# A change to a kernel

A Trainium2 kernel in raw Bass. Each change is traced through the code before it is run; then its result is given, and at the end why.

## The inputs

From the reference program:

~~~python
D_MODEL = 1024
BATCH = 1
SEQ = 256
DEPTH = 2
N_META = 16
BLOCK = 128
SSD_HEADS = 8
SSD_HEAD_DIM = 64
SSD_D = SSD_HEADS * SSD_HEAD_DIM
SSD_GROUPS = 2
SSD_STATE = 64
SSD_CONV = 4
SSD_CONV_DIM = SSD_D + 2 * SSD_GROUPS * SSD_STATE
FOX_HEADS = 4
FOX_HEAD_DIM = 64
FOX_D = FOX_HEADS * FOX_HEAD_DIM
MLA_HEADS = 4
MLA_Q_LORA = 256
MLA_KV_LORA = 128
MLA_NOPE = 64
MLA_ROPE = 32
MLA_V = 64
MLA_D = MLA_HEADS * MLA_V
ROPE_THETA = 10000.0
D_MIX = SSD_D + FOX_D + MLA_D
IN_SIZES = [SSD_D, SSD_CONV_DIM, SSD_HEADS,
            FOX_D, FOX_D, FOX_D, FOX_HEADS,
            MLA_Q_LORA, MLA_KV_LORA, MLA_ROPE]
N_IN = sum(IN_SIZES)
IN_SPLITS = [int(s) for s in np.cumsum(IN_SIZES)[:-1]]
D_FF = 2816
ALPHA = (2 * DEPTH) ** 0.25
BETA = (8 * DEPTH) ** -0.25
EPS = 1e-5
POOL_WIDTH = D_MODEL // 4
FOURIER_WIDTH = D_MODEL // 4
ATTN_WIDTH = D_MODEL // 2
POOL_WINDOWS = (2, 4, 8, 16)
N_POOL_GROUPS = len(POOL_WINDOWS)
POOL_GROUP_DIM = POOL_WIDTH // N_POOL_GROUPS
def setup_inputs(seed=0):
    out = dict(first_inputs(seed))
    for name, value in second_inputs(seed + 1).items():
        if name != "x":
            out[name + "_2"] = value
    return out
def setup_inputs(seed=0):
    import zlib
    import numpy as np
    out = dict(_drawn_inputs(seed))
    spreads = {}
    factors = {'conv_b': 3.887,
     'd_skip': 8.0,
     'ssd_norm_g': 5.646,
     'mla_q_norm_g': 8.0,
     'mla_kv_norm_g': 8.0,
     'lam_k1_2': 5.152,
     'lam_k2_2': 8.0}
    for name, (base, spread) in spreads.items():
        noise = np.random.default_rng([zlib.crc32(name.encode()), seed]).standard_normal(out[name].shape)
        drawn = base * np.exp(spread * noise) if base else spread * noise
        out[name] = __import__('jax').numpy.asarray(drawn.astype(out[name].dtype))
    for name, factor in factors.items():
        out[name] = (out[name] * factor).astype(out[name].dtype)
    return out
~~~

## The kernel

This version passes the check below. Parts that the changes do not touch are left out, as marked.

~~~python
from collections import namedtuple
from contextlib import ExitStack
import numpy as np
import concourse.bass as bass
from concourse import mybir
F32 = mybir.dt.float32
F32R = mybir.dt.float32r
ALU = mybir.AluOpType
ACT = mybir.ActivationFunctionType
AX_X = mybir.AxisListType.X
P = 128
D = 1024
# ... lines 13 to 15 left out
N_META = 16
T1 = SEQ + N_META
# ... lines 18 to 51 left out
QTILES = [(0, N_META), (N_META, P), (N_META + P, P)]
OUT_T = [T1, T2]
Q_FIRST = [0, 1]
RESID_BLOCK = 12
QUERY_BLOCKS = (*FQ, *range(Z0, Z0 + 4))
def first_token(l, i):
    return N_META * Q_FIRST[l] if i in QUERY_BLOCKS else 0
KEYS = [t + n for t, n in QTILES]
S_COL = [0, KEYS[0], KEYS[0] + KEYS[1]]
S_W = sum(KEYS)
PT_K1, PT_META, PT_END1, PT_END2, PT_W = 2 * P, 3 * P, 3 * P + N_META, 3 * P + N_META + 48, 4 * P
# ... lines 63 to 84 left out
for _name, _w in (("ident", 128), ("onesD", 128), ("ones256", 128), ("ones128", 128), ("eps1", 1), ("eps2", 1), ("one", 1),
# ... lines 86 to 94 left out
def shape_constants():
    c = np.zeros((P, CONSTS_W), np.float32)
    def put(name, a, rows=slice(0, P)):
        a = np.asarray(a, np.float64).astype(np.float32)
        c[rows, CC[name]:CC[name] + a.shape[1]] = a
    put("ident", np.eye(P))
# ... lines 101 to 108 left out
    put("rep", np.tile(np.eye(32), (1, 4)), slice(0, 32))
    put("reprot", np.tile(r32, (1, 4)), slice(0, 32))
# ... lines 111 to 117 left out
        for pair in range(4):
            sel[row + pair, pair] = 1.0
        for pair in range(2):
# ... lines 121 to 154 left out
        self.sem, self.per_layer, self.start = sem, per_layer, start
    def at(self, layer, n):
        return layer * self.per_layer + (n + self.start)
def build(nc, hidden0, w_up, w_down, w_in1, w_out1, w_in2, w_out2, prm1, prm2, consts, out):
    with ExitStack() as ctx:
# ... lines 160 to 163 left out
        def signal(name, per_layer, start=0):
            return Signal(sem(name), per_layer, start)
# ... lines 166 to 198 left out
        ps = ctx.enter_context(nc.psum_tensor("ps", [P, 8, 512], F32))
# ... lines 200 to 210 left out
        def con(name, w=128, rows=slice(0, P)):
            return cst[rows, CC[name]:CC[name] + w]
        def par(table, name, k=0, w=1, rows=slice(0, P)):
# ... lines 214 to 252 left out
        ident = con("ident")
# ... lines 254 to 301 left out
        normed = sem("normed")
        out_ready = sem("out_ready")
        h_ready = sem("h_ready")
        h_scaled = sem("h_scaled")
        spread = sem("spread")
        rows_copied = sem("rows_copied")
        xh_ready = sem("xh_ready")
        CREDIT, START = 2, 1
        NH = FOX_HEADS + MLA_HEADS
        PAIRS = NH // 2
        conv_seed = signal("conv_seed", 6)
        conv_done = signal("conv_done", 1)
        xc_ready = signal("xc_ready", 1)
        proj_scaled = signal("proj_scaled", IN1)
        proj_ready = signal("proj_ready", IN1)
        rows_u = signal("rows_u", 1)
        rows_ln = signal("rows_ln", 1)
        rows_ready = signal("rows_ready", 1)
        mla_sq = signal("mla_sq", 1)
        mla_sum = signal("mla_sum", 1)
        mla_ss = signal("mla_ss", 1)
        mla_rstd = signal("mla_rstd", 1)
        cqn_ready = signal("cqn_ready", 1)
        kr_raw = signal("kr_raw", 1)
        kr_ready = signal("kr_ready", 1)
        uq_done = signal("uq_done", 1)
        ukv_done = signal("ukv_done", 1)
        qn_ready = signal("qn_ready", 1)
        kv_ready = signal("kv_ready", 1)
        qrot_done = signal("qrot_done", 1)
        qr_ready = signal("qr_ready", 1)
        vf_t = signal("vf_t", 2)
        vf_ready = signal("vf_ready", 2)
        o_copied = signal("o_copied", 3)
        xs_t = signal("xs_t", 3)
        tok_ready = signal("tok_ready", 3)
        rows_t = signal("rows_t", 1)
        tokrow_ready = signal("tokrow_ready", 1)
        g_ready = signal("g_ready", 1)
        g_masked = signal("g_masked", 1)
        decay = signal("decay", 4)
        ssd_w = signal("ssd_w", 4)
        y_ready = signal("y_ready", 4)
        y_taken = signal("y_taken", 4)
        yz_ready = signal("yz_ready", 4)
        sqy_ready = signal("sqy_ready", 2)
        yss_ready = signal("yss_ready", 1)
        yrstd_ready = signal("yrstd_ready", 1)
        ssd_cat = signal("ssd_cat", 4)
        s_ready = signal("s_ready", PAIRS)
        nm_ready = signal("nm_ready", NH)
        exp_done = signal("exp_done", NH)
# ... lines 354 to 359 stand in the diff
        folded = signal("folded", 1)
        pq_done = signal("pq_done", 1)
        pq_ready = signal("pq_ready", 1)
        uv_done = signal("uv_done", 1)
        cosine_ready = signal("cosine_ready", 1)
        f2_ready = signal("f2_ready", 1)
        f3_done = signal("f3_done", 1)
        a_t = signal("a_t", 1)
        a_tok = signal("a_tok", 1)
        pm_done = signal("pm_done", 1)
        pm_ready = signal("pm_ready", 1)
        py_done = signal("py_done", 1)
        v_t = signal("v_t", ATT_HEADS)
        v_ready = signal("v_ready", ATT_HEADS)
        lam_dot = signal("lam_dot", 1)
        lam_exp = signal("lam_exp", 1)
        s2_ready = signal("s2_ready", ATT_HEADS)
        nm2_ready = signal("nm2_ready", 4 * ATT_HEADS)
        exp2_done = signal("exp2_done", ATT_HEADS)
        a2_ready = signal("a2_ready", ATT_HEADS)
        t2_ready = signal("t2_ready", ATT_HEADS)
        at2_ready = signal("at2_ready", ATT_HEADS)
        o2_ready = signal("o2_ready", ATT_HEADS)
        o2_sq = signal("o2_sq", ATT_HEADS)
        o2_ss = signal("o2_ss", 2)
        o2_rstd = signal("o2_rstd", 3)
        att_cat = signal("att_cat", ATT_HEADS)
        cat2_hi = signal("cat2_hi", KD)
        xc = take(6, T1)
        xtok = take(3, 512)
        tok_cum = take(3, 64)
        tok_dt = take(3, 64)
        vfox = take(3, 256)
        vmla = take(3, 256)
        cqn = take(3, T1)
        qn = take(2, T1)
        qr = take(T1)
        kn = take(2, T1)
        kr = take(T1)
        qraw = take(T1)
        row_u = take(T1)
        row_l = take(T1)
        row_sp = take(T1)
        row_cum = take(T1)
        prob = take(4, S_W)
        ptr = take(2, PT_W)
        rot_t = prob.rearrange("p a w -> p (a w)")[:, 3 * T1:5 * T1].rearrange("p (a t) -> p a t", a=2)
        lat_sq = prob.rearrange("p a w -> p (a w)")[:, 0:3 * T1].rearrange("p (a t) -> p a t", a=3)
        ssd_sq = (silu, prod)
        decays = cst[:, CC_FIRST:CC_FIRST + SSD_HEADS * S_W].rearrange("p (h w) -> p h w", h=SSD_HEADS)
        gmask = cst[:, CC_FIRST + SSD_HEADS * S_W:CC_FIRST + (SSD_HEADS + 2) * S_W].rearrange("p (g w) -> p g w", g=2)
        assert CC_FIRST + (SSD_HEADS + 2) * S_W <= CC_W
# ... lines 412 to 433 left out
        ROWS = slice(ROW0, P)
        head_rows = lambda hh: slice(64 * (hh % 2), 64 * (hh % 2) + 64)
# ... lines 436 to 452 left out
        IN_BANKS, PAIR_BANK, T_BANK = 3, 3, 5
# ... lines 454 to 509 left out
        def _(pe):
            mm = nc.tensor.matmul
            tr = nc.tensor.transpose
# ... lines 513 to 536 left out
            def first_pair(turn, event, bank, T, xs=None, before={}, order=range(KD), ready=x_ready):
                xa, xb = xs or x_of(T)
                pe.wait_ge(lo_done, turn * 4 + 2)
                for n, k in enumerate(order):
# ... lines 541 to 543 left out
                    for u in range(2):
                        high, low = (narrow_at(w, TIGHT, 0, u)[:, k, :] for w in (w_hi, w_lo))
                        last = three(ps[:, bank + u, 0:T], high, low, xa[:, k, 0:T], xb[:, k, 0:T],
# ... lines 547 to 684 left out
            def mixer1(l, turn0, event):
# ... lines 686 to 700 left out
                def rotary_key():
                    pe.wait_ge(proj_ready.sem, proj_ready.at(l, MISC + 1))
                    krope = pj[0:ROPE, MISC, :]
                    mm(ps[:, 3, 0:T1], con("rep", rows=slice(0, ROPE)), krope, start=True, stop=True)
                    mm(ps[:, 4, 0:T1], con("reprot", rows=slice(0, ROPE)), krope, start=True, stop=True)\
                        .then_inc(kr_raw.sem, 1)
                def token_rows():
                    pe.wait_ge(rows_ready.sem, rows_ready.at(l, 1))
                    for i, (t, n) in enumerate(TILES):
                        for r, src in enumerate((row_cum, row_sp)):
                            c = (2 * i + r) * 64
                            last = tr(ps[0:n, 7, c:c + 64], src[ROWS, t:t + n], ident[ROWS, ROWS])
# ... lines 713 to 737 left out
                def token_inputs():
                    pe.wait_ge(xc_ready.sem, xc_ready.at(l, 1))
                    pe.wait_ge(qr_ready.sem, qr_ready.at(l, 1))
                    for i, (t, n) in enumerate(TILES):
                        for c in range(4):
                            last = tr(ps[0:n, X_BANK[i], P * c:P * c + P], xc[:, c, t:t + n], ident)
                        last.then_inc(xs_t.sem, 1)
                def ssd_g():
                    pe.wait_ge(tok_ready.sem, tok_ready.at(l, 2))
                    for i, (t, n) in enumerate(TILES):
                        for g in range(2):
                            rows = slice(64 * g, 64 * g + 64)
                            last = mm(ps[0:n, T_BANK + g, TRI[i]:TRI[i] + TRI_W[i]], xc[rows, 4, t:t + n], xc[rows, 5, t:T1],
                                      start=True, stop=True)
                    last.then_inc(g_ready.sem, 1)
                def ssd_y(c):
# ... lines 754 to 757 left out
                    if c == 2:
                        pe.wait_ge(proj_scaled.sem, proj_scaled.at(l, 18))
                        pe.wait_ge(pt_ready.sem, pt_ready.at(l, 3))
# ... lines 761 to 778 left out
                def fox_values(c):
                    pe.wait_ge(proj_ready.sem, proj_ready.at(l, FV[c] + 1))
                    if c == 0:
                        pe.wait_ge(tok_ready.sem, tok_ready.at(l, 3))
                    else:
                        pe.wait_ge(o_copied.sem, o_copied.at(l, 3))
                    for i, (t, n) in enumerate(TILES):
                        last = tr(ps[0:n, V_BANK, P * i:P * i + P], pj[:, FV[c], t:t + n], ident)
                    last.then_inc(vf_t.sem, 1)
                def att_s(pair):
                    if pair == 0:
                        pe.wait_ge(kr_ready.sem, kr_ready.at(l, 1))
                        pe.wait_ge(qr_ready.sem, qr_ready.at(l, 1))
                    else:
                        pe.wait_ge(nm_ready.sem, nm_ready.at(l, 2 * pair))
                    fox, half = pair % 2 == 1, pair // 2
                    if fox:
                        pe.wait_ge(proj_ready.sem, proj_ready.at(l, FK[half] + 1))
                    heads = (2 * pair, 2 * pair + 1)
                    order = (2, 1, 0)[:3 - Q_FIRST[l]]
                    def dst(i, e):
                        return ps[0:QTILES[i][1], PAIR_BANK + e, S_COL[i]:S_COL[i] + KEYS[i]]
                    for i in order:
                        (t, n), kw = QTILES[i], KEYS[i]
                        for e, n_ in enumerate(heads):
                            hr = head_rows(n_)
                            if fox:
                                q, k = pj[hr, FQ[half], t:t + n], pj[hr, FK[half], 0:kw]
                            else:
                                q, k = qn[hr, half, t:t + n], kn[hr, half, 0:kw]
                            mm(dst(i, e), q, k, start=i == 2, stop=False)
                    for i in order[::-1]:
                        (t, n), kw = QTILES[i], KEYS[i]
                        for e, n_ in enumerate(heads):
                            if not fox:
                                r0 = ROPE * (2 * half + e)
                                q, k = qr[r0:r0 + ROPE, t:t + n], kr[r0:r0 + ROPE, 0:kw]
                            else:
                                rr = slice(ROW_GROUP[e], ROW_GROUP[e] + 32)
                                c0 = P * (4 + half)
                                q, k = con("sel", 6 * P)[rr, c0:c0 + n], row_cum[rr, 0:kw]
                            last = mm(dst(i, e), q, k, start=False, stop=i == 2)
                    last.then_inc(s_ready.sem, 1)
                def att_t(pair):
                    pe.wait_ge(p_ready.sem, p_ready.at(l, pair + 1))
                    if pair == 0:
                        pe.wait_ge(g_masked.sem, g_masked.at(l, 1))
                    else:
                        pe.wait_ge(pt_ready.sem, pt_ready.at(l, pair))
                    ends = slice(64, P)
                    c1, c2 = S_COL[1], S_COL[2]
                    for e in range(2):
                        bank, p = T_BANK + e, prob[:, (2 * pair + e) % 4, :]
# ... lines 832 to 841 stand in the diff
                def att_o(pair):
                    pe.wait_ge(pt_ready.sem, pt_ready.at(l, pair + 1))
                    if pair == 0:
                        pe.wait_ge(vf_ready.sem, vf_ready.at(l, 1))
                    elif pair < 3:
                        pe.wait_ge(o_copied.sem, o_copied.at(l, pair))
                    else:
                        pe.wait_ge(vf_ready.sem, vf_ready.at(l, 2))
                    v, half = vfox if pair % 2 else vmla, pair // 2
                    heads = [(ps[64 * e:64 * e + 64, O_BANK[pair], :], ptr[:, e, :],
                              slice(HD * (2 * half + e), HD * (2 * half + e) + HD)) for e in range(2)]
                    t1, t2 = QTILES[1][0], QTILES[2][0]
                    for o, p, hd in heads:
                        mm(o[:, t1:T1], v[:, 0, hd], p[:, 0:2 * P], start=True, stop=False)
                    for o, p, hd in heads:
                        mm(o[:, t2:T1], v[:, 1, hd], p[:, PT_K1:PT_K1 + P], start=False, stop=False)
                    for o, p, hd in heads:
                        mm(o[:, t2 - N_META:t2], v[0:N_META, 1, hd], p[0:N_META, PT_END1 + 48:PT_END1 + 64],
                           start=False, stop=False)
                    for o, p, hd in heads:
                        last = mm(o[:, T1 - N_META:T1], v[0:N_META, 2, hd], p[0:N_META, PT_W - N_META:PT_W],
                                  start=False, stop=True)
                    if Q_FIRST[l] == 0:
                        for o, p, hd in heads:
                            last = mm(o[:, 0:N_META], v[0:N_META, 0, hd], p[0:N_META, PT_META:PT_END1], start=True, stop=True)
                    last.then_inc(o_ready.sem, 1)
                first_pair(turn0, event, 0, N1, None,
                           {3: lambda: mean(l * 3, T1), 5: lambda: level_variance(l * 3, T1)})
                blocks(2, 4)
                rotary_key()
                latent_sums()
                block(5)
                token_rows()
                block(6)
                up_queries()
                block(7)
                block(8)
                up_keys_values()
                block(9)
                block(10)
                rotate_queries()
                block(11)
                att_s(0)
                block(12)
                att_s(1)
                block(13)
                token_inputs()
                block(14)
                ssd_g()
                att_s(2)
                block(15)
                att_t(0)
                fox_values(0)
                block(16)
                att_o(0)
                att_t(1)
                att_s(3)
# ... lines 899 to 910 left out
            def mixer2(l, turn0, event, norm):
# ... lines 912 to 922 left out
                def token_sums():
                    pe.wait_ge(pq_ready.sem, pq_ready.at(l, 1))
                    for e, (name, bank) in enumerate((("cs", 6), ("ss", 7))):
                        for b in range(2):
                            last = mm(ps[:, bank, HALF * b:HALF * (b + 1)], pq[:, 2 * e + b, :], con(name, HALF),
# ... lines 928 to 937 left out
                def a_transposes():
                    pe.wait_ge(proj2_ready.sem, proj2_ready.at(l, IN2))
                    pe.wait_ge(v_ready.sem, v_ready.at(l, ATT_HEADS))
                    for b in range(2):
                        for i in range(2):
                            c = 256 * b + P * i
                            last = tr(ps[:, 7, c:c + P], pj[:, A0 + b, P * i:P * i + P], ident)
# ... lines 945 to 973 left out
                def v_transposes(hh):
# ... lines 975 to 977 left out
                    for i in range(2):
                        c = 256 * (hh % 2) + P * i
                        last = tr(ps[:, 7, c:c + P], pj[:, V[hh], P * i:P * i + P], ident)
                    last.then_inc(v_t.sem, 1)
                def att_t(hh):
# ... lines 983 to 985 left out
                    for i in range(2):
                        for k in range(2):
                            c = 256 * k + P * i
                            last = tr(ps[:, T2_BANK, c:c + P], attn[:, hh % 2, i, P * k:P * k + P], ident)
# ... lines 990 to 1084 left out
        def _(act):
            fn = nc.scalar.activation
            def hi_unit(j, u, width, place=TIGHT):
                if width == W_NARROW:
                    fn(narrow_at(w_hi, place, j, u), narrow_raw(j, u), ACT.Copy).then_inc(hi_done, 1)
                else:
                    c = slice(u * width, (u + 1) * width)
                    fn(w_hi[:, j, c], raw[:, j, c], ACT.Copy).then_inc(hi_done, 1)
# ... lines 1093 to 1112 left out
            def first_cast(it, j, T):
                act.wait_ge(first_products, it * 2 + j + 1)
                f = slice(it * 2 + j, it * 2 + j + 1)
                src = pj[:, j:j + 1, 0:T] if it == 0 else prod[:, j:j + 1, 0:T]
                fn(hid_of(T)[0][:, f, 0:T], src, ACT.Copy).then_inc(first_casts, 1)
# ... lines 1118 to 1204 left out
            def plain_columns(gain, bias, T):
                plain_hi, _ = plain_of(T)
                for n, name in enumerate((bias, gain)):
                    fn(plain_hi[:, :, T + n:T + n + 1], plain_par(name, 0, KD).rearrange("p (k a) -> p k a", a=1), ACT.Copy)
# ... lines 1209 to 1246 left out
            def level_norm(norm, next_turn, T):
                act.wait_ge(mean_ready, norm + 1)
                fn(neg_mean[:, 0:T], ps[:, 6, 0:T], ACT.Copy, scale=-1.0)
# ... lines 1250 to 1255 left out
            def level_up(q, turn0, level, T):
# ... lines 1257 to 1260 left out
                def pair(it, j, width):
# ... lines 1262 to 1271 left out
                    f = slice(f, f + 1) if isinstance(f, int) else bass.ds(f, 1)
                    fn(hid_of(T)[0][:, f, 0:T], prod[:, j:j + 1, 0:T], ACT.Copy).then_inc(cast_done, 1)
# ... lines 1274 to 1283 left out
            def before_mixer_down(turn0, norm, T):
                for m in range(KD):
                    last = m == KD - 1
                    split_next(turn0 + m // 2, m % 2, W_NARROW if last else W_WIDE)
                    if last:
                        for n, name in enumerate(("ln1b", "ln1g")):
                            fn(x_hi[:, :, T + n:T + n + 1], par(P1, name, 0, KD).rearrange("p (k a) -> p k a", a=1), ACT.Copy)
# ... lines 1291 to 1297 left out
            def crossing_norm(norm, next_turn, T):
                act.wait_ge(mean_ready, norm + 1)
                fn(neg_mean[:, 0:T], ps[:, 6, 0:T], ACT.Copy, scale=-1.0).then_inc(mean_negated, 1)
# ... lines 1301 to 1356 left out
            def mixer1(l, turn0):
                def weights(unit):
                    hi_next(turn0 * 4 + unit, BESIDE_274 if unit < IN1 else TIGHT)
# ... lines 1360 to 1366 left out
                    act.drain()
                    fn(row_l[ROWS, :], row_l[ROWS, :], ACT.Exp, scale=-1.0)
                    fn(acoef[ROWS, :], par(P1, "alog", rows=ROWS), ACT.Exp)
                    act.drain()
                    fn(row_l[ROWS, :], row_l[ROWS, :], ACT.Ln, bias=con("one", 1, ROWS)).then_inc(rows_ln.sem, 1)
                def latent_squares():
                    act.drain()
                    fn(lat_sq, pj[:, CKV:CKV + 3, :], ACT.Square).then_inc(mla_sq.sem, 1)
                def latent_rstd():
                    act.wait_ge(mla_ss.sem, mla_ss.at(l, 1))
                    fn(std[:, :, :], ps[:, 5:7, 0:T1], ACT.Ln, bias=con("eps1", 1))
                    act.drain()
                    fn(std[:, :, :], std[:, :, :], ACT.Exp, scale=-0.5).then_inc(mla_rstd.sem, 1)
                def seed(c):
                    act.drain()
                    fn(xc[:, c, :], pj[:, XBC0 + c, :], ACT.Identity, bias=par(P1, "convb", c),
                       scale=par(P1, "convw", CONV * c + CONV - 1)).then_inc(conv_seed.sem, 1)
                def queries():
                    act.wait_ge(uq_done.sem, uq_done.at(l, 1))
                    m0 = first_token(l, FQ[0])
                    fn(qn[:, :, m0:T1], ps[:, 5:7, m0:T1], ACT.Copy)
                    fn(qraw[:, m0:T1], ps[:, 7, m0:T1], ACT.Copy).then_inc(qn_ready.sem, 1)
                def silus():
                    act.drain()
                    act.wait_ge(conv_done.sem, conv_done.at(l, 1))
                    fn(xc, xc, ACT.Silu).then_inc(xc_ready.sem, 1)
                    load_log_exp()
                def gates():
                    for i in range(Z0, Z0 + 4):
                        act.wait_ge(proj_scaled.sem, proj_scaled.at(l, i + 1))
                        kept_tokens = pj[:, i, first_token(l, i):T1]
                        fn(kept_tokens, kept_tokens, ACT.Silu, bias=wblk[:, i:i + 1]).then_inc(proj_ready.sem, 1)
                    load_log_exp()
                def decay_pair(pair):
                    if pair == 0:
                        act.wait_ge(tokrow_ready.sem, tokrow_ready.at(l, 1))
                        act.wait_ge(spread, (l + 1) * 16 * len(TILES))
                    for e in range(2):
                        for i, (t, n) in enumerate(TILES):
                            d = decays[0:n, 2 * pair + e, TRI[i]:TRI[i] + TRI_W[i]]
                            fn(d, d, ACT.Relu, bias=tok_cum[0:n, i, 32 * e + pair:32 * e + pair + 1], scale=-1.0)
                    act.drain()
                    both = decays[:, 2 * pair:2 * pair + 2, :]
                    fn(both, both, ACT.Exp, scale=-1.0).then_inc(decay.sem, 1)
                def exps(n_):
                    act.wait_ge(nm_ready.sem, nm_ready.at(l, n_ + 1))
                    s = n_ % 4
                    for i, (t, n) in list(enumerate(QTILES))[Q_FIRST[l]:]:
                        p = prob[0:n, s, S_COL[i]:S_COL[i] + KEYS[i]]
                        last = fn(p, p, ACT.Exp, bias=nmax1[0:n, s, i:i + 1], scale=-1.0, accum_out=asum1[0:n, s, i:i + 1])
                    last.then_inc(exp_done.sem, 1)
                def pt_copy(pair):
# ... lines 1419 to 1427 stand in the diff
                    else:
                        act.wait_ge(o_ready.sem, o_ready.at(l, pair + 1))
                    T = OUT_T[l]
                    src = cqn[:, pair, T1 - T:T1] if pair < 3 else ps[:, O_BANK[pair], T1 - T:T1]
                    fn(cat1(T)[0][:, O_SLOT[pair], 0:T], src, ACT.Copy).then_inc(cat_hi.sem, 1)
                def ssd_squares(g):
                    act.wait_ge(yz_ready.sem, yz_ready.at(l, 2 * g + 2))
                    fn(ssd_sq[g][:], xc[:, 2 * g:2 * g + 2, :], ACT.Square).then_inc(sqy_ready.sem, 1)
                def ssd_rstd():
                    act.wait_ge(yss_ready.sem, yss_ready.at(l, 1))
                    for g in range(2):
                        fn(std[:, g, :], ps[:, YSS_BANK[g], 0:T1], ACT.Ln, bias=con("eps1", 1))
                    act.drain()
                    fn(std[:, :, :], std[:, :, :], ACT.Exp, scale=-0.5).then_inc(yrstd_ready.sem, 1)
                def residual(*chunks):
                    for k in chunks:
                        act.wait_ge(h_scaled, l * KD + (k + 1))
                        fn(h[:, k, :], h[:, k, :], ACT.Identity, scale=par(P1, "ln1g", k), bias=par(P1, "ln1b", k))\
                            .then_inc(h_ready, 1)
                def ssd_high(c):
                    act.wait_ge(ssd_cat.sem, ssd_cat.at(l, c + 1))
                    fn(cat1(OUT_T[l])[0][:, SSD_SLOT + c, 0:OUT_T[l]], pj[:, c, T1 - OUT_T[l]:T1], ACT.Copy).then_inc(cat_hi.sem, 1)
                weights(4)
                bias(0)
                bias(1)
                weights(5)
                bias(2)
                rows()
                weights(6)
                bias(3)
                latent_squares()
                weights(7)
                bias(4)
                seed(0)
                latent_rstd()
                weights(8)
                bias(5)
                seed(1)
                weights(9)
                bias(6)
                seed(2)
                queries()
                weights(10)
                bias(7)
                seed(3)
                weights(11)
                bias(8)
                seed(4)
                decay_pair(0)
                weights(12)
                bias(9)
                seed(5)
# ... lines 1480 to 1528 left out
            def mixer2(l, turn0):
                def weights(unit):
                    turn, j, u = turn0 + unit // 4, (unit // 2) % 2, unit % 2
                    act.wait_ge(raw_landed[j], turn * 16 + 16)
                    act.wait_ge(unit_used, turn0 * 4 + (unit - 3 + START))
                    hi_unit(j, u, W_NARROW)
                def halves(bank):
                    return ps[:, bank, :].rearrange("p (a t) -> p a t", a=2)
# ... lines 1537 to 1539 left out
                def f_tokens():
                    act.wait_ge(pq_done.sem, pq_done.at(l, 1))
                    fn(first_row, ps[:, 6, 510:512], ACT.Copy)
                    fn(pq, ps[:, 5, :].rearrange("p (e d) -> p e d", e=4), ACT.Copy).then_inc(pq_ready.sem, 1)
# ... lines 1544 to 1549 left out
                def fourier_high():
                    act.wait_ge(f3_done.sem, f3_done.at(l, 1))
                    fn(cat_hi2[:, 2:4, :], halves(6), ACT.Copy).then_inc(cat2_hi.sem, 2)
                def a_tokens():
                    act.wait_ge(a_t.sem, a_t.at(l, 1))
                    fn(atok, halves(7), ACT.Copy).then_inc(a_tok.sem, 1)
                def window_means():
                    act.wait_ge(pm_done.sem, pm_done.at(l, 1))
                    fn(poolm, halves(5), ACT.Copy).then_inc(pm_ready.sem, 1)
# ... lines 1559 to 1570 left out
                def v_tokens(hh):
                    act.wait_ge(v_t.sem, v_t.at(l, hh + 1))
                    c = 256 * (hh % 2)
                    fn(vtok[:, :, P * hh:P * hh + P], ps[:, 7, c:c + 256].rearrange("p (i d) -> p i d", i=2), ACT.Copy)\
                        .then_inc(v_ready.sem, 1)
                def at_copy(hh):
# ... lines 1577 to 1579 left out
                    fn(attn_t[:, hh % 2, :, :], halves(T2_BANK), ACT.Copy).then_inc(at2_ready.sem, 1)
# ... lines 1581 to 1591 left out
                def att_high(hh):
                    act.wait_ge(att_cat.sem, att_cat.at(l, hh + 1))
                    fn(cat_hi2[:, 4 + hh, :], pj[:, Q[hh], 0:T2], ACT.Copy).then_inc(cat2_hi.sem, 1)
# ... lines 1595 to 1640 left out
            def opening(landed, k0, k1, done, pieces):
                act.wait_ge(landed, 16)
                for u in range(2):
                    fn(first_part(w_hi, u, k0, k1), first_part(raw, u, k0, k1), ACT.Copy).then_inc(done, 1)
                for i in pieces:
                    act.wait_ge(h_in[i], 16)
                    for k in range(*H_PIECES[i]):
                        fn(x1_hi[:, k, 0:T1], h[:, k, :], ACT.Copy).then_inc(xh_first, 1)
# ... lines 1649 to 1695 left out
        def _(dve):
# ... lines 1697 to 1700 left out
            def lo_unit(turn, j, u, width, place=TIGHT):
# ... lines 1702 to 1704 left out
                else:
                    c = slice(u * width, (u + 1) * width)
# ... lines 1707 to 1712 left out
            def up(q, turn0, T, *last_waits, crossing=False, place=TIGHT):
# ... lines 1714 to 1728 left out
                def low_product(it, j):
                    f = slice(it * 2 + j, it * 2 + j + 1)
# ... lines 1731 to 1733 left out
                def give(it, j):
# ... lines 1735 to 1739 left out
                    f = slice(f, f + 1) if isinstance(f, int) else bass.ds(f, 1)
# ... lines 1741 to 1792 left out
            def resid(alpha, m, bank, T):
                c = slice(m, m + 1) if isinstance(m, int) else bass.ds(m, 1)
                dst = h[:, c, T1 - T:T1]
                v.scalar_tensor_tensor(out=dst, in0=dst, scalar=alpha, in1=ps[:, bank:bank + 1, 0:T],
                                       op0=ALU.mult, op1=ALU.add).then_inc(resid_ready, 1)
            def plain_columns(level, gain, bias, T):
                plain_hi, plain_lo = plain_of(T)
                dve.wait_ge(plain_high_done, level * KD + 1)
                for n, name in enumerate((bias, gain)):
                    c = slice(T + n, T + n + 1)
# ... lines 1803 to 1860 left out
            def level_up(q, turn0, level, T):
                ha, hb = hid_of(T)
                def pair(it, j, width):
# ... lines 1864 to 1890 left out
                    f = slice(f, f + 1) if isinstance(f, int) else bass.ds(f, 1)
# ... lines 1892 to 1943 left out
            def before_mixer_down(l, turn0, T, gains=None, offsets=None):
                for m in range(KD):
# ... lines 1946 to 1955 left out
                    if last:
                        dve.wait_ge(xh_ready, l * KD + 1)
                        for n, name in enumerate(("ln1b", "ln1g")):
                            col = slice(T + n, T + n + 1)
# ... lines 1960 to 2051 left out
            def mixer1(l, turn0):
# ... lines 2053 to 2072 left out
                def rotate(dst, plain, bank, ready, m):
                    v.tensor_tensor(rot_t[:, 0, m:T1], plain[:, m:T1], con("cos", T1)[:, m:T1], ALU.mult)
                    v.tensor_tensor(rot_t[:, 1, m:T1], ps[:, bank, m:T1], con("sin", T1)[:, m:T1], ALU.mult)
# ... lines 2076 to 2123 left out
                def weights(unit):
                    lo_next(turn0 * 4 + unit, BESIDE_274 if unit < IN1 else TIGHT)
                def masked_g():
                    dve.wait_ge(g_ready.sem, g_ready.at(l, 1))
                    full, rest = slice(0, TRI[2]), slice(TRI[2], S_W)
                    tri = con("tri", S_W)
                    for g in range(2):
                        v.tensor_tensor(gmask[:, g, full], ps[:, T_BANK + g, full], tri[:, full], ALU.mult)
                        last = v.tensor_tensor(gmask[0:16, g, rest], ps[0:16, T_BANK + g, rest], tri[0:16, rest], ALU.mult)
                    last.then_inc(g_masked.sem, 1)
                    dve.drain()
                def ssd_weights(pair):
                    dve.wait_ge(decay.sem, decay.at(l, pair + 1))
                    g = pair // 2
                    full, rest = slice(0, TRI[2]), slice(TRI[2], S_W)
                    heads = slice(2 * pair, 2 * pair + 2)
                    v.tensor_tensor(decays[:, heads, full], decays[:, heads, full],
                                    gmask[:, g:g + 1, full].broadcast_to([P, 2, TRI[2]]), ALU.mult)
                    v.tensor_tensor(decays[0:16, heads, rest], decays[0:16, heads, rest],
                                    gmask[0:16, g:g + 1, rest].broadcast_to([16, 2, 16]), ALU.mult).then_inc(ssd_w.sem, 1)
                def skip(c):
                    dve.wait_ge(y_ready.sem, y_ready.at(l, c + 1))
                    v.scalar_tensor_tensor(out=xc[:, c, :], in0=xc[:, c, :], scalar=par(P1, "dskip", c),
                                           in1=ps[:, Y_BANK[c], 0:T1], op0=ALU.mult, op1=ALU.add).then_inc(y_taken.sem, 1)
                def gate(c):
                    dve.drain()
                    dve.wait_ge(proj_ready.sem, proj_ready.at(l, Z0 + 4))
                    m = first_token(l, Z0)
                    v.tensor_tensor(xc[:, c, m:T1], xc[:, c, m:T1], pj[:, Z0 + c, m:T1], ALU.mult).then_inc(yz_ready.sem, 1)
                def fox_values(c):
                    dve.wait_ge(vf_t.sem, vf_t.at(l, c + 1))
                    v.tensor_copy(vfox[:, 0:2, P * c:P * c + P], ps[:, V_BANK, 0:2 * P].rearrange("p (a b) -> p a b", a=2))
                    v.tensor_copy(vfox[0:16, 2, P * c:P * c + P], ps[0:16, V_BANK, 2 * P:3 * P]).then_inc(vf_ready.sem, 1)
                def output(pair):
                    dve.wait_ge(o_ready.sem, o_ready.at(l, pair + 1))
                    v.tensor_copy(cqn[:, pair, :], ps[:, O_BANK[pair], 0:T1]).then_inc(o_copied.sem, 1)
                def maxima(n_):
                    dve.wait_ge(s_ready.sem, s_ready.at(l, n_ // 2 + 1))
                    if n_ >= 4:
                        dve.wait_ge(t_ready.sem, t_ready.at(l, n_ // 2 - 1))
                    s = n_ % 4
                    for i, (t, n) in list(enumerate(QTILES))[Q_FIRST[l]:]:
                        c = slice(S_COL[i], S_COL[i] + KEYS[i])
                        last = v.tensor_tensor_reduce(out=prob[0:n, s, c], in0=ps[0:n, PAIR_BANK + n_ % 2, c],
                                                      in1=con("after", S_W)[0:n, c],
                                                      scale=-(FOX_SCALE if n_ // 2 % 2 else MLA_SCALE), scalar=3.0e38,
                                                      op0=ALU.add, op1=ALU.min, accum_out=nmax1[0:n, s, i:i + 1])
                    last.then_inc(nm_ready.sem, 1)
                def normalise(n_):
                    dve.wait_ge(exp_done.sem, exp_done.at(l, n_ + 1))
                    s = n_ % 4
                    v.reciprocal(rsum1[:, s, 0:3], asum1[:, s, 0:3])
                    dve.drain()
                    for i, (t, n) in list(enumerate(QTILES))[Q_FIRST[l]:]:
                        p = prob[0:n, s, S_COL[i]:S_COL[i] + KEYS[i]]
# ... lines 2179 to 2184 stand in the diff
                    src = cqn[:, pair, T1 - T:T1] if pair < 3 else ps[:, O_BANK[pair], T1 - T:T1]
                    v.tensor_tensor(cat1(T)[1][:, k, 0:T], src, cat1(T)[0][:, k, 0:T].bitcast(F32), ALU.subtract).then_inc(x_ready, 1)
                def ssd_low(c):
                    dve.wait_ge(cat_hi.sem, cat_hi.at(l, SSD_SLOT + c + 1))
                    T, k = OUT_T[l], SSD_SLOT + c
                    v.tensor_tensor(cat1(T)[1][:, k, 0:T], pj[:, c, T1 - T:T1], cat1(T)[0][:, k, 0:T].bitcast(F32), ALU.subtract)\
                        .then_inc(x_ready, 1)
                def ssd_norm(c):
                    v.scalar_tensor_tensor(out=pj[:, c, :], in0=xc[:, c, :], scalar=par(P1, "ssdg", c),
                                           in1=std[:, c // 2, :], op0=ALU.mult, op1=ALU.mult).then_inc(ssd_cat.sem, 1)
                scale(0)
                scale(1)
                weights(4)
                row_arguments()
                scale(2)
                weights(5)
                scale(3)
                weights(6)
                row_sums()
                scale(4)
                weights(7)
                rotary_key()
                scale(5)
                latents()
                token_rows()
                weights(8)
                convolution(0)
                scale(6)
                convolution(1)
                weights(9)
                scale(7)
                convolution(2)
                weights(10)
                scale(8)
                weights(11)
                convolution(3)
                keys_values()
                scale(9)
                weights(12)
                convolution(4)
                scale(10)
                rotary_queries()
                weights(13)
                convolution(5)
                scale(11)
                maxima(0)
                maxima(1)
                weights(14)
                scale(12)
                weights(15)
                maxima(2)
                maxima(3)
                scale(13)
                token_inputs(0)
                token_inputs(1)
                token_inputs(2)
                weights(16)
                normalise(0)
                normalise(1)
                scale(14)
                weights(17)
                masked_g()
                normalise(2)
                normalise(3)
                scale(15)
                weights(18)
                fox_values(0)
                maxima(4)
                maxima(5)
                scale(16)
                weights(19)
                output(0)
                maxima(6)
                maxima(7)
                normalise(4)
                normalise(5)
                scale(17)
                weights(20)
                output(1)
                for pair in range(4):
                    ssd_weights(pair)
                scale(18)
                weights(21)
                output(2)
                skip(0)
                skip(1)
                gate(0)
                skip(2)
                gate(1)
                skip(3)
                gate(2)
                gate(3)
                normalise(6)
                normalise(7)
                scale(19)
                o_low(0)
# ... lines 2281 to 2286 stand in the diff
                ssd_low(0)
                ssd_norm(2)
# ... lines 2289 to 2297 stand in the diff
                    v.tensor_tensor(prod[:, 0, 0:128], par(P2, "lamq", 0, 128), par(P2, "lamk", 0, 128), ALU.mult)
                    dve.drain()
                    v.reduce_sum(lam_s, prod[:, 0, 0:128].rearrange("p (a b) -> p a b", a=2), AX_X)\
                        .then_inc(lam_dot.sem, 1)
                    v.tensor_scalar(g_lam, par(P2, "headg", 0, 4), par(P2, "onemlam"), None, ALU.mult)
                def lambda_sum():
                    dve.wait_ge(lam_exp.sem, lam_exp.at(l, 1))
                    v.tensor_scalar(neg_lam, lam_e[:, 1:2], lam_e[:, 0:1], par(P2, "laminit"), ALU.subtract, ALU.subtract)
                def mirrored_sums():
                    dve.wait_ge(cosine_ready.sem, cosine_ready.at(l, 1))
                    sine = ps[:, 7, 0:2 * HALF].rearrange("p (a s) -> p a s", a=2)
                    v.tensor_tensor(y4[:, :, 0:HALF], cosine, sine, ALU.add)
                    v.tensor_tensor(y4[:, :, T2 - 1:HALF - 1:-1], cosine[:, :, 1:HALF - 1], sine[:, :, 1:HALF - 1], ALU.subtract)\
                        .then_inc(f2_ready.sem, 1)
                def fourier_low():
                    dve.wait_ge(cat2_hi.sem, cat2_hi.at(l, 2))
                    v.tensor_tensor(cat_lo2[:, 2:4, :], ps[:, 6, :].rearrange("p (a t) -> p a t", a=2),
                                    cat_hi2[:, 2:4, :].bitcast(F32), ALU.subtract).then_inc(x_ready, 2)
                def pool_low():
                    dve.wait_ge(cat2_hi.sem, cat2_hi.at(l, KD))
                    for b in range(2):
                        v.scalar_tensor_tensor(out=cat_lo2[:, b, :], in0=ps[:, 1, 256 * b:256 * b + T2],
                                               scalar=par(P2, "pscale", b), in1=cat_hi2[:, b, :].bitcast(F32),
                                               op0=ALU.mult, op1=ALU.subtract).then_inc(x_ready, 1)
                def maxima(hh):
                    dve.drain()
                    dve.wait_ge(s2_ready.sem, s2_ready.at(l, hh + 1))
                    s = hh % 2
                    for j in range(2):
                        for i in range(2):
                            c = 2 * j + i
                            v.tensor_tensor_reduce(out=prob2[:, s, c, :], in0=ps[:, S2_BANK + j, 256 * i:256 * i + T2],
                                                   in1=alibi[:, hh, i, :], scale=-ATT_SCALE, scalar=3.0e38,
                                                   op0=ALU.add, op1=ALU.min, accum_out=nmax[:, s, c:c + 1])\
                                .then_inc(nm2_ready.sem, 1)
                def difference(hh):
                    dve.wait_ge(exp2_done.sem, exp2_done.at(l, hh + 1))
                    if hh >= 2:
                        dve.wait_ge(t2_ready.sem, t2_ready.at(l, hh - 1))
                    s = hh % 2
                    v.reciprocal(rsum[:, s, :], asum[:, s, :])
                    dve.drain()
                    v.tensor_scalar(rlam[:, s, :], rsum[:, s, 2:4], neg_lam, None, ALU.mult)
                    for i in range(2):
                        v.tensor_scalar(prob2[:, s, i, :], prob2[:, s, i, :], rsum[:, s, i:i + 1], None, ALU.mult)
                    dve.drain()
                    for i in range(2):
                        last = v.scalar_tensor_tensor(out=attn[:, s, i, :], in0=prob2[:, s, 2 + i, :],
                                                      scalar=rlam[:, s, i:i + 1], in1=prob2[:, s, i, :],
                                                      op0=ALU.mult, op1=ALU.add)
                    last.then_inc(a2_ready.sem, 1)
# ... lines 2349 to 2362 left out
                def weights(unit):
                    lo_unit(turn0 + unit // 4, (unit // 2) % 2, unit % 2, W_NARROW)
# ... lines 2365 to 2617 left out
        last = l == DEPTH - 1
# ... lines 2619 to 2661 left out
~~~

## The check

Each version is built for the chip and then run in the instruction-level simulator with its race detector on. The run must end, and the outputs must be finite and agree with the reference within bounds. A version can fail by a data race, a semaphore race, a deadlock, NaN or inf, wrong values, a read of memory that it has not written, or a refusal by the build. The simulator fills memory that was never written with NaN and refuses most reads of bytes that still belong to an earlier tile.

## Change 1, to the kernel above

~~~diff
--- before.py
+++ after.py
@@ -354,6 +354,7 @@
         p_ready = signal("p_ready", PAIRS)
         t_ready = signal("t_ready", PAIRS)
         pt_ready = signal("pt_ready", PAIRS)
+        pt_ends_ready = signal("pt_ends_ready", 1)
         o_ready = signal("o_ready", PAIRS)
         cat_hi = signal("cat_hi", KD)
         proj2_ready = signal("proj2_ready", IN2)
@@ -832,10 +833,12 @@
                         tr(ps[:, bank, 0:P], p[:, c1:c1 + P], ident)
                         tr(ps[:, bank, P:2 * P], p[:, c2:c2 + P], ident)
                         tr(ps[:, bank, PT_K1:PT_K1 + P], p[:, c2 + P:c2 + 2 * P], ident)
+                    if Q_FIRST[l] == 0:
+                        for e in range(2):
+                            bank, p = T_BANK + e, prob[:, (2 * pair + e) % 4, :]
+                            tr(ps[0:N_META, bank, PT_META:PT_END1], p[0:N_META, 0:N_META], ident[0:N_META, 0:N_META])
                     for e in range(2):
                         bank, p = T_BANK + e, prob[:, (2 * pair + e) % 4, :]
-                        if Q_FIRST[l] == 0:
-                            tr(ps[0:N_META, bank, PT_META:PT_END1], p[0:N_META, 0:N_META], ident[0:N_META, 0:N_META])
                         tr(ps[0:N_META, bank, PT_END2:PT_W], p[ends, c2 + 2 * P:S_W], ident[ends, ends])
                         last = tr(ps[0:N_META, bank, PT_END1:PT_END1 + 64], p[ends, c1 + P:c2], ident[ends, ends])
                     last.then_inc(t_ready.sem, 1)
@@ -1419,9 +1422,13 @@
                     act.wait_ge(t_ready.sem, t_ready.at(l, pair + 1))
                     if pair > 0:
                         act.wait_ge(o_ready.sem, o_ready.at(l, pair))
-                    fn(ptr[:, :, 0:PT_META], ps[:, T_BANK:T_BANK + 2, 0:PT_META], ACT.Copy)
+                    if pair == 3:
+                        act.wait_ge(pt_ends_ready.sem, pt_ends_ready.at(l, 1))
+                    last = fn(ptr[:, :, 0:PT_META], ps[:, T_BANK:T_BANK + 2, 0:PT_META], ACT.Copy)
                     c = slice(PT_META if Q_FIRST[l] == 0 else PT_END1, PT_W)
-                    fn(ptr[0:N_META, :, c], ps[0:N_META, T_BANK:T_BANK + 2, c], ACT.Copy).then_inc(pt_ready.sem, 1)
+                    if pair < 3:
+                        last = fn(ptr[0:N_META, :, c], ps[0:N_META, T_BANK:T_BANK + 2, c], ACT.Copy)
+                    last.then_inc(pt_ready.sem, 1)
                 def o_high(pair):
                     if pair < 3:
                         act.wait_ge(o_copied.sem, o_copied.at(l, pair + 1))
@@ -2179,6 +2186,11 @@
                         last = v.tensor_scalar(p, p, rsum1[0:n, s, i:i + 1], None, ALU.mult)
                     if n_ % 2 == 1:
                         last.then_inc(p_ready.sem, 1)
+                def last_pt_ends():
+                    dve.wait_ge(t_ready.sem, t_ready.at(l, 4))
+                    dve.wait_ge(o_ready.sem, o_ready.at(l, 3))
+                    c = slice(PT_META if Q_FIRST[l] == 0 else PT_END1, PT_W)
+                    v.tensor_copy(ptr[0:N_META, :, c], ps[0:N_META, T_BANK:T_BANK + 2, c]).then_inc(pt_ends_ready.sem, 1)
                 def o_low(pair):
                     dve.wait_ge(cat_hi.sem, cat_hi.at(l, O_SLOT[pair] + 1))
                     T, k = OUT_T[l], O_SLOT[pair]
@@ -2281,6 +2293,7 @@
                 o_low(1)
                 o_low(2)
                 fox_values(1)
+                last_pt_ends()
                 dve.wait_ge(yrstd_ready.sem, yrstd_ready.at(l, 1))
                 ssd_norm(0)
                 ssd_norm(1)
@@ -2289,9 +2302,9 @@
                 ssd_low(1)
                 ssd_norm(3)
                 ssd_low(2)
-                weights(22)
                 ssd_low(3)
                 o_low(3)
+                weights(22)
                 weights(23)
             def mixer2(l, turn0):
                 def lambda_dots():
~~~

### Trace

1. The diff, in order.
 - New `pt_ends_ready = signal("pt_ends_ready", 1)`.
 - PE `att_t`: the layer-0 META transposes (banks 5 and 6, columns 384:400) move into their own loop before the END2/END1 loop.
 - ACT `pt_copy`: pair 3 waits for `pt_ends_ready`, keeps the wide copy 0:384, drops the 16-row copy, and puts `pt_ready` on the last copy made.
 - DVE gets `last_pt_ends`, which copies `ps[0:16, 5:7, c]` to `ptr[0:16, :, c]`.
 - It is called after `fox_values(1)`, before the `yrstd_ready` wait.
 - `weights(22)` moves behind `ssd_low(3)` and `o_low(3)`.

2. Columns of the transposes. PT_K1=256, PT_META=384, PT_END1=400, PT_END2=448, PT_W=512. META writes 384:400, END2 writes 448:512, END1 writes 400:464. END2 and END1 share 448:464, and END1 must land last. The new loop still issues END2 and then END1 for each bank, so 448:464 holds END1's values. META overlaps neither. For e=0 the bank is 5 and for e=1 it is 6; the new loop recomputes both `bank` and `p`, with prob slots (2·pair+e)%4: 0,1 for pair 0, and 2,3 for pair 3.

3. Does the reordering bring different row tiles together in one bank? META reads partitions 0:16 and END2 reads 64:128, both into one bank. In the old order META of bank 5 was directly followed by END2 of bank 5. In the new order META of bank 6 stands between them. For bank 6, END2 and END1 of bank 5 now stand between META and END2. No same-bank pair of different row tiles is brought closer. The preceding full-height transposes into bank 6 still precede META of bank 5, a different bank. For layer 1, `Q_FIRST[l] == 0` is false and the order is as before. Nothing accumulates in these columns, so `has_written` bits do not matter. `last` is bound in the final loop to END1 of e=1, and the Trainium skill's TensorE page states that matmuls complete in program order, so `t_ready` covers META too.

4. `pt_copy` for pairs 0 to 2: the wide copy, then the 16-row copy, whose `last` carries the increment. That is one increment per pair, on the later of two FIFO instructions. For pair 3, `last` is the wide copy and again increments once. The layer total stays 4 = PAIRS, so `pt_ready.at(l, k)` keeps its meaning in layer 1.

5. New signal values: one increment per layer, per_layer=1, start 0. `at(0,1)=1`, `at(1,1)=2`. A single producer (DVE) and a single waiter (ACT). Could the layer-1 increment satisfy the layer-0 wait? The wait needs only 1, which layer 0 supplies, and layer 1's value 2 requires the second call. The counts match.

6. Is the DVE source complete? `dve.wait_ge(t_ready.sem, t_ready.at(l, 4))` is PE's `att_t(3)` end. Layer 0 has c=384:512, all written by META, END1 and END2 on rows 0:16; layer 1 has c=400:512, written by END1 and END2. Every byte is written. The operand is a VectorE read of PSUM into SBUF, [16,2,128] or [16,2,112], one tensor input, which is legal.

7. Could the DVE write into `ptr` meet `att_o(2)`'s reads? `o_ready.at(l, 3)` is pair 2's last matmul, and that wait stands before the copy. The ACT copy of pair 2 was finished before `att_o(2)` by `pt_ready.at(l, 3)`. Both WAR and WAW are ordered.

8. Do ACT and DVE read banks 5 and 6 at once? ACT waits for `pt_ends_ready` before its wide copy, so its read starts after DVE's copy completes. The later PE writer of those banks is gated as before by ACT's copy, and ACT's copy now follows DVE's; a gate on `pt_ready.at(l, 4)` therefore covers both reads. Within the printed code `att_o(3)` waits for `pt_ready.at(l, 4)`, which implies the DVE write through ACT. Its reads of `p[0:N_META, PT_END1 + 48:...]`, `PT_W - N_META` and PT_META find pair 3's bytes.

9. Can the queues lock? The new chain is ACT `pt_copy(3)` → DVE `last_pt_ends` → what stands before it on DVE, `o_low(0..2)` and `fox_values(1)` among it. `o_low(2)` waits for `cat_hi`, which ACT supplies in `o_high(2)` after `o_copied` 3. That closes if ACT issues `o_high(0..2)` before `pt_copy(3)`. The ACT call order is in left-out lines, so this cannot be confirmed. The waits inside `o_high(0..2)` need only `output(2)`, while `pt_copy(3)` needs `normalise(7)` much later on DVE, so the natural order is compatible.

10. The other input, `fox_values(1)` on DVE, waits for `vf_t` 2. PE's `fox_values(1)` waits for `proj_ready` and `o_copied` 3, and must precede `att_o(3)`, which waits for `vf_ready` 2. None of these needs `pt_ready` 4. `t_ready` 4 needs `p_ready` 4 (from `normalise(7)`, earlier on DVE) and `pt_ready` 3. DVE's later `yrstd_ready` wait is not needed by any printed wait of `att_t(3)`. No cycle appears in printed lines.

11. `weights(22)` later. Who needs unit 22 before `o_low(3)`? `first_pair` waits `lo_done, turn * 4 + 2`, that is units 20 and 21, both split by `weights(20)` and `weights(21)` earlier on DVE. `o_high(3)` needs `o_ready` 4, from `att_o(3)`, with no unit 22. A raw slot is released later, which would matter only to an ACT split of the following turn; the printed lines put no such split before `o_high(3)`. `lo_done` still counts 22 and then 23 in order.

12. Did `weights(22)` separate a producer from `ssd_low(3)`? `ssd_norm(3)` writes `pj[:, 3]`, and `ssd_low(3)` reads it after `cat_hi`, which ACT raises after `ssd_cat` 4. That semaphore chain supplies the order. `o_low(3)` likewise waits for `cat_hi` behind ACT's read of `O_BANK[3]`, so the bank is not read by both. The order of `x_ready` increments is unchanged.

13. Weighing: no certain fault was found. The riskiest new access is DVE's write to `ptr[0:16, :, c]`, closed by `o_ready.at(l, 3)` before it and by ACT's `pt_ends_ready` wait after it. The residual doubt is the unprinted ACT order of `o_high(2)` and `pt_copy(3)`, where the wrong order would be a deadlock. The forecast is a pass.

Verdict before the run: it passes the check (chance of passing: 84 in 100).

### Result

The version passed the check.

## Why change 1 passed

A near version failed with a data race:

~~~text
PsumBankConflict: PSUM bank conflict (core 0): Activation READ(ps) and the earlier DVE READ(ps) both use PSUM bank 5, partitions 0-31, and nothing orders them: the earlier instruction is DVE instruction #437 and engine Activation is only synchronized with DVE instructions through #431.
Prior Instruction I-12733 : DVE TensorCopy wait:S[o_ready]>=3 out=[dt.float32@scratch_50_set+11008:[[12048, 16], [512, 2], [1, 128]]] in=[dt.float32@ps_set+2944:[[4096, 16], [512, 2], [1, 128]]]  update:S[pt_ends_ready]++1
[cut]
~~~

From that version to this one:

~~~diff
--- before.py
+++ after.py
@@ -845,6 +845,4 @@
                 def att_o(pair):
                     pe.wait_ge(pt_ready.sem, pt_ready.at(l, pair + 1))
-                    if pair == 3:
-                        pe.wait_ge(pt_ends_ready.sem, pt_ends_ready.at(l, 1))
                     if pair == 0:
                         pe.wait_ge(vf_ready.sem, vf_ready.at(l, 1))
@@ -1425,4 +1423,6 @@
                     if pair > 0:
                         act.wait_ge(o_ready.sem, o_ready.at(l, pair))
+                    if pair == 3:
+                        act.wait_ge(pt_ends_ready.sem, pt_ends_ready.at(l, 1))
                     last = fn(ptr[:, :, 0:PT_META], ps[:, T_BANK:T_BANK + 2, 0:PT_META], ACT.Copy)
                     c = slice(PT_META if Q_FIRST[l] == 0 else PT_END1, PT_W)
~~~

The change gives the last pair's copy out of PSUM to two engines. DVE's `last_pt_ends` reads rows 0:16 of banks 5 and 6, and ACT's `fn(ptr[:, :, 0:PT_META], ps[:, T_BANK:T_BANK + 2, 0:PT_META], ACT.Copy)` reads all partitions of the same banks. Their columns are disjoint, but the PSUM page's rule counts by bank and 32-partition quadrant, and two reads collide as well.

Both engines wait for `t_ready` 4 and `o_ready` 3, so those waits would let them start together. What separates them is `act.wait_ge(pt_ends_ready.sem, pt_ends_ready.at(l, 1))`, placed before ACT's wide copy: DVE's increment fires when its copy completes.

The near version had that wait on PE, in `att_o` under `if pair == 3`. This made the matmuls wait for DVE's bytes in `ptr` but left ACT free. The message names that gap: an Activation READ of `ps` against DVE's TensorCopy, marked `wait:S[o_ready]>=3` and `update:S[pt_ends_ready]++1`, on bank 5, partitions 0-31, with Activation synchronized with DVE only through #431 while the copy is #437.

With the wait on ACT, PE needs none of its own: `att_o(3)` waits for `pt_ready` 4, which ACT raises after passing DVE's signal.

On a chip. No chip run of this version is shown, and a pass in the simulator leaves that open.

The trace in hindsight. The forecast was right. Step 8 decided it: ACT's read starts after DVE's copy completes, and `pt_ready` 4 carries DVE's write to PE. Step 13 names the write to `ptr` as the riskiest new access, yet the near run shows the paired PSUM reads were; it does cite ACT's wait.

False: step 3, "No same-bank pair of different row tiles is brought closer". Between the previous pair's END1 of bank 6 (partitions 64:128) and META of bank 6 (0:16) there stood in this pair's `att_t`, besides the full-height transposes, META, END2 and END1 of bank 5; now META of bank 5 alone.

Steps 9 and 10 rested partly on the left-out ACT and PE call order. The pass settles the deadlock doubt in the simulator.

To carry over. When a copy out of PSUM is divided between ACT and DVE, check that one engine waits for the other's completion wherever they share a bank and quadrant, even for two reads of disjoint columns; a wait on the later consumer does not order the two readers.
